# A change to a kernel

A Trainium2 kernel in raw Bass. Each change is traced through the code before it is run; then its result is given, and at the end why.

## The inputs

From the reference program:

~~~python
D_MODEL = 1024
BATCH = 1
SEQ = 512
DEPTH = 2
GRID_W = 64
CTX_LEN = 256
D_SSM = 512
D_FNET = 512
SSM_GROUP = 16
N_SSM_GROUPS = D_SSM // SSM_GROUP
STATE = 64
N_FNET_HEADS = 4
FNET_HEAD = D_FNET // N_FNET_HEADS
D_FF = 2816
N_MOD = 9
EPS = 1e-6
DT_MIN = 1e-3
DT_MAX = 1e-1
POS_BASE = 10000.0
kernel_name = "hybrid_s5_fnet_macaron_adaln_block"
_drawn_inputs = setup_inputs
def setup_inputs(seed: int = 0) -> dict:
    key = jax.random.key(seed)
    ks = jax.random.split(key, 24)
    f32 = jnp.float32
    D = D_MODEL
    G, P, H = N_SSM_GROUPS, STATE, SSM_GROUP
    nrm = lambda k, shape, s: jax.random.normal(k, shape, f32) * s
    n_idx = jnp.arange(P, dtype=f32)
    return {
        "x": nrm(ks[0], (BATCH, SEQ, D), 1.0),
        "c": nrm(ks[1], (BATCH, D), 1.0),
        "ctx": nrm(ks[2], (BATCH, CTX_LEN, D), 1.0),
        "c_ctx": nrm(ks[3], (D,), 1.0),
        "w_ada": nrm(ks[4], (DEPTH, D, N_MOD * D), 0.5 * D ** -0.5),
        "b_ada": nrm(ks[5], (DEPTH, N_MOD * D), 0.01),
        "norm_g": 1.0 + nrm(ks[6], (DEPTH, 6, D), 0.02),
        "ffn1_gu": nrm(ks[7], (DEPTH, D, 2 * D_FF), D ** -0.5),
        "ffn1_down": nrm(ks[8], (DEPTH, D_FF, D), D_FF ** -0.5),
        "ffn2_gu": nrm(ks[9], (DEPTH, D, 2 * D_FF), D ** -0.5),
        "ffn2_down": nrm(ks[10], (DEPTH, D_FF, D), D_FF ** -0.5),
        "w_in": nrm(ks[11], (DEPTH, D, D_SSM + D_FNET), D ** -0.5),
        "w_out": nrm(ks[12], (DEPTH, D_SSM + D_FNET, D), (D_SSM + D_FNET) ** -0.5),
        "ssm_lam_re": -0.5 + nrm(ks[13], (DEPTH, 2, G, P), 0.01),
        "ssm_lam_im": math.pi * n_idx + nrm(ks[14], (DEPTH, 2, G, P), 0.01),
        "ssm_log_dt": jax.random.uniform(ks[15], (DEPTH, 2, G), f32, math.log(DT_MIN), math.log(DT_MAX)),
        "ssm_b_re": nrm(ks[16], (DEPTH, 2, G, P, H), (2 * H) ** -0.5),
        "ssm_b_im": nrm(ks[17], (DEPTH, 2, G, P, H), (2 * H) ** -0.5),
        "ssm_c_re": nrm(ks[18], (DEPTH, 2, G, H, P), 2 ** -0.5),
        "ssm_c_im": nrm(ks[19], (DEPTH, 2, G, H, P), 2 ** -0.5),
        "ssm_d": nrm(ks[20], (DEPTH, D_SSM), 1.0),
        "w_glu": nrm(ks[21], (DEPTH, D_SSM, D_SSM), D_SSM ** -0.5),
        "w_fmix": nrm(ks[22], (DEPTH, N_FNET_HEADS, FNET_HEAD, FNET_HEAD), FNET_HEAD ** -0.5),
    }
def setup_inputs(seed=0):
    import zlib
    import numpy as np
    out = dict(_drawn_inputs(seed))
    spreads = {}
    factors = {'b_ada': 3.746, 'norm_g': 4.388, 'ssm_lam_re': 8.0}
    for name, (base, spread) in spreads.items():
        noise = np.random.default_rng([zlib.crc32(name.encode()), seed]).standard_normal(out[name].shape)
        drawn = base * np.exp(spread * noise) if base else spread * noise
        out[name] = __import__('jax').numpy.asarray(drawn.astype(out[name].dtype))
    for name, factor in factors.items():
        out[name] = (out[name] * factor).astype(out[name].dtype)
    return out
~~~

## The kernel

This version passes the check below. Parts that the changes do not touch are left out, as marked.

~~~python
import math
from contextlib import ExitStack
import numpy as np
import concourse.bass as bass
from concourse import mybir
DEPTH, D, SEQ, CTX = 2, 1024, 512, 256
TOK = SEQ + CTX
FF = 2816
KC = D // 128
FC = FF // 128
NMOD = 9
EPS = 1e-6
GRID_W = 64
DS = 512
HC = DS // 128
GH = 16
NST = 64
T8 = 8
NCH = TOK // T8
CCH = CTX // T8
NPAIR = 16
LD = 2 * NPAIR
QP = NPAIR // HC
QT = 2 * QP
QG = 2 * QP
STRIP = (2 * T8 - 1) * GH
NPIV = 7
RAW_SLOTS, SPLIT_SLOTS = 4, 3
# ... lines 29 to 39 left out
def build(nc, x, c, ctx_in, c_ctx, w_ada, b_ada, norm_g, ffn1_gu, ffn1_down, ffn2_gu, ffn2_down, w_in, w_out,
# ... lines 41 to 45 left out
    def sb(name, shape, kb, dt=f32):
        return nc.alloc_sbuf_tensor_at(name, shape, dt, offset=BASE + int(kb * K))
    def sem(name):
        return stack.enter_context(nc.semaphore(name))
    def scratch(name, shape):
        return nc.dram_tensor(name, shape, f32, kind="Internal").ap()
# ... lines 52 to 102 left out
    CTr = sb("CTr", [128, LD, GH], 122)
    CTi = sb("CTi", [128, LD, GH], 124)
    BbR = sb("BbR", [128, LD, GH], 126)
    BbI = sb("BbI", [128, LD, GH], 128)
    crow = sb("crow", [128, 2, 4, 128], 130)
    V = sb("V", [128, 2, QT, 128], 130)
    brow = sb("brow", [128, 2, LD, GH], 138)
    gt = sb("gt", [128, 2, QT, 128], 138)
    W = sb("W", [128, 2, QT, 128], 146)
# ... lines 112 to 114 left out
    UP = sb("UP", [128, HC, T8, NCH], 170)
    VTm = sb("VTm", [128, 2, QT, 128], 182)
    strip = sb("strip", [16, QG, STRIP], 190)
    EG = sb("EG", [128, 2, QT, NCH], 198)
    et = sb("et", [128, 2, QT, 32], 204)
    pt = sb("pt", [128, 4, LD], 204)
    piv = sb("piv", [128, NPIV, 2, LD], 206)
    seqC = sb("seqC", [128, 4, SEQ], 24)
    ctxCS = sb("ctxCS", [128, 2, 2, CTX], 32)
    seqS = sb("seqS", [128, 4, SEQ], 48)
    CW = sb("CW", [128, HC, 2, 128], 56)
# ... lines 126 to 144 stand in the diff
    sg2 = sb("sg2", [128, 2, TOK], 186)
    ostage = sb("ostage", [128, 4, D], 24)
    ps = stack.enter_context(nc.psum_tensor("ps", [128, 8, 512], f32))
    W_d = scratch("W_d", [DEPTH, HC, 128, 2 * QT * 128])
    VT_d = scratch("VT_d", [DEPTH, HC, 128, 2 * QT * 128])
    E_d = scratch("E_d", [DEPTH, HC, 128, 2 * QT * NCH])
    strip_d = scratch("strip_d", [DEPTH, HC, 16, QG * STRIP])
    u_d = scratch("u_d", [DEPTH, HC, 128, TOK])
    y_d = scratch("y_d", [DEPTH, HC, 128, QG * NCH])
    raw_ready = [sem(f"raw_ready{i}") for i in range(RAW_SLOTS)]
    w_hi = sem("w_hi")
    w_lo = sem("w_lo")
    w_used = sem("w_used")
    dve_chain, act_chain, pool_chain = sem("dve_chain"), sem("act_chain"), sem("pool_chain")
    counts = {"dve": 0, "act": 0, "pool": 0}
    def dlink(dve, ins):
        counts["dve"] += 1
        ins.then_inc(dve_chain, 1)
    def dsync(dve):
        dve.wait_ge(dve_chain, counts["dve"])
# ... lines 165 to 169 left out
    def plink(pool, ins):
        counts["pool"] += 1
        ins.then_inc(pool_chain, 1)
        pool.wait_ge(pool_chain, counts["pool"])
# ... lines 174 to 179 left out
    NPH = FC // 2
    BODIES = (NPH - 1) // 2
    ROWS = 16 * (2 + 2 * 16)
    SET_A = 16 * (2 + T8)
    SET_C = 16 * (1 + T8)
    FFN_COUNTS = {"down_ready": (KC - 1) * NPH, "gate_read": FC, "up_read": FC, "down_read": KC * (NPH + 1),
                  "mid_hi": FC, "mid_lo": FC}
# ... lines 187 to 193 stand in the diff
    gate_read = sem("gate_read")
    up_read = sem("up_read")
    down_read = sem("down_read")
    mid_hi = sem("mid_hi")
    mid_lo = sem("mid_lo")
    sq_y = sem("sq_y")
# ... lines 200 to 225 left out
    e_store = sem("e_store")
    u_store = sem("u_store")
# ... lines 228 to 230 left out
    cw = sem("cw")
    pq_ps = sem("pq_ps")
    pq = sem("pq")
    f_ps = sem("f_ps")
    f_hi = sem("f_hi")
    f_lo = sem("f_lo")
# ... lines 237 to 243 stand in the diff
    y_back = sem("y_back")
    y_sum = sem("y_sum")
    gelu = sem("gelu")
    g_hi = sem("g_hi")
    g_lo = sem("g_lo")
    glu_ps = sem("glu_ps")
# ... lines 250 to 254 left out
    set_a = [sem("set_a0"), sem("set_a1")]
    set_c = [sem("set_c0"), sem("set_c1")]
# ... lines 257 to 265 left out
        F.tag, F.layer, F.tok0, F.ride0, F.base = tag, layer, tok0, ride0, unit
# ... lines 267 to 273 left out
        N.layer, N.k, N.tok0, N.weight = layer, k, tok0, weight
# ... lines 275 to 277 left out
        N.layer, N.k, N.tok0 = layer, k, tok0
# ... lines 279 to 281 left out
        M = Section("mix", MIX_COUNTS)
        M.tag, M.layer, M.base = tag, layer, unit
        unit += 8 + 2 + 8
        M.late = [unit + 2]
        M.tok0 = CTX if layer == DEPTH - 1 else 0
        M.c0 = M.tok0 // T8
# ... lines 288 to 311 left out
    def halves(tok0):
        return [(CTX, SEQ)] if tok0 else [(0, TOK // 2), (TOK // 2, TOK // 2)]
# ... lines 314 to 317 left out
    def load_unit(sp, i, r, F_base, src):
        n = F_base + i
        if n >= RAW_SLOTS:
            sp.wait_ge(w_lo, n - RAW_SLOTS + 1 + 12 * r)
        dst = raw[:, n % RAW_SLOTS, :]
        if len(src.shape) == 3:
            dst = dst.rearrange("p (k c) -> p k c", k=src.shape[1])
        sp.dma_start(dst, src).then_inc(raw_ready[n % RAW_SLOTS], 16)
    def split_hi(act, n, r=0):
# ... lines 327 to 329 left out
        if n >= SPLIT_SLOTS:
            act.wait_ge(w_used, n - SPLIT_SLOTS + 1 + 12 * r)
        nc.scalar.activation(wH[:, n % SPLIT_SLOTS, :], raw[:, n % RAW_SLOTS, :], ACT.Copy).then_inc(w_hi, 1)
    def split_lo(dve, n, r=0):
# ... lines 334 to 336 left out
        nc.vector.tensor_tensor(wL[:, n % SPLIT_SLOTS, :], raw[:, n % RAW_SLOTS, :],
                                wH[:, n % SPLIT_SLOTS, :].bitcast(f32), ALU.subtract).then_inc(w_lo, 1)
    def three(pairs, dst, first, last):
        n = 0
        for wh, wl, xh, xl in pairs:
            for a, b in ((wh, xh), (wh, xl), (wl, xh)):
                ins = nc.tensor.matmul(dst, a, b, start=first and n == 0, stop=last and n == 3 * len(pairs) - 1)
                n += 1
        return ins
    def project(tok0, slot, wpairs, xh, xl, shift=0):
        for i, (t0, w) in enumerate(halves(tok0)):
            t0 -= shift
            ins = three([(a, b, xh[:, k, t0:t0 + w], xl[:, k, t0:t0 + w]) for k, (a, b) in enumerate(wpairs)],
                        ps[:, 2 * slot + i, 0:w], True, True)
        return ins
    def wtile(n, cols=128):
        s = n % SPLIT_SLOTS
        return (wH[:, s, :].rearrange("p (k c) -> p k c", c=cols), wL[:, s, :].rearrange("p (k c) -> p k c", c=cols))
    def first_groups(pe, base, count, pre):
        pe.wait_ge(w_lo, base + count)
        for k in range(KC):
            pe.wait_ge(h_lo, KC * pre.nth + k + 1)
            for u in range(count):
                wh, wl = wtile(base + u)
# ... lines 361 to 363 left out
                if k == KC - 1:
                    ins.then_inc(w_used, 1)
# ... lines 366 to 381 left out
    def ada_dma(pool, R, r, layer, ride_in_layer):
        if R >= 2:
            pool.wait_ge(ada_used, R - 1 + 4 * r)
        src = w_ada[layer].rearrange("(k p) n -> p k n", p=128)
        pool.dma_start(adaW[:, R % 2, :, :],
                       src[:, :, bass.ds(ride_in_layer * (RIDE * 128), RIDE * 128)]).then_inc(ada_ready[R % 2], 16)
# ... lines 388 to 406 left out
    def ada_turn(pe, R, r, bank, col):
        pe.wait_ge(ada_rows, R + 1 + 4 * r)
        nc.tensor.transpose(ps[:, bank, col:col + 128], modrow[:], ident[:]).then_inc(ada_turned, 1)
# ... lines 410 to 423 left out
    def ffn_tensor(pe, F, pre):
        def gate_up(i, r, j, later, ride, units=(0, 1)):
            for u in units:
# ... lines 427 to 436 left out
                pe.wait_ge(w_lo, n + 1 + 12 * r)
                wh, wl = wtile(n)
                project(F.tok0, 2 * j + u, [(wh[:, k, :], wl[:, k, :]) for k in range(KC)], hH, hL)\
                    .then_inc(w_used, 1)
        def down(i, r, p, last):
            n = F.base + i
            pe.wait_ge(w_lo, n + 2 + 12 * r)
# ... lines 444 to 459 left out
            ins.then_inc(w_used, 2)
# ... lines 461 to 478 left out
    def ffn_scalar(act, F, N):
        def gate(i, r, f, ride):
            act.wait_ge(w_used, F.base + i + 1 + 12 * r)
# ... lines 482 to 489 left out
        def up(i, r, f):
            act.wait_ge(up_read, F.n0["up_read"] + f + 1 + 4 * r)
            nc.scalar.activation(midH[:, f % 4, F.tok0:TOK], midF[:, f % 2, F.tok0:TOK], ACT.Copy).then_inc(mid_hi, 1)
# ... lines 493 to 509 left out
    def ffn_vector(dve, F):
        for m in range(KC):
            nc.vector.memset(yT[:, m, F.tok0:TOK], 0.0).then_inc(down_read, 1)
        def up(i, r, f):
            dve.wait_ge(w_used, F.base + i + 1 + 12 * r)
# ... lines 515 to 522 left out
            nc.vector.tensor_tensor(midL[:, f % 4, F.tok0:TOK], midF[:, f % 2, F.tok0:TOK],
                                    midH[:, f % 4, F.tok0:TOK].bitcast(f32), ALU.subtract).then_inc(mid_lo, 1)
        def down(i, r, p):
            for m in range(KC):
                if m < KC - 1:
                    dve.wait_ge(down_ready, F.n0["down_ready"] + 7 * p + m + 1 + 14 * r)
                else:
                    dve.wait_ge(w_used, F.base + i + 2 + 12 * r)
                dve.wait_ge(down_read, F.n0["down_read"] + 8 * p + m + 1 + 16 * r)
                nc.vector.tensor_tensor(sb_pair(yT[:, m, :], F.tok0), ps_pair(m % 4, F.tok0),
                                        sb_pair(yT[:, m, :], F.tok0), ALU.add).then_inc(down_read, 1)
# ... lines 534 to 585 left out
    def spread_matmuls(pe, bank_ctx, bank_lat, tok0):
        for b in range(tok0 // 128, TOK // 128):
            bank, col = (bank_ctx, b * 128) if b < 2 else (bank_lat, b * 128 - CTX)
# ... lines 589 to 603 left out
    def root(act, bank, tok0, nth, ready, done):
        b = tok0 // 128
        act.wait_ge(ready, nth + 1)
        nc.scalar.activation(sumsq[:, b:6], ps[:, bank, b:6], ACT.Sqrt, bias=ones[:, 1:2], scale=1.0 / D).then_inc(done, 1)
# ... lines 608 to 619 left out
        for t0, t1, v in token_segments(N.tok0):
# ... lines 621 to 689 left out
    def quarter_scratch(t, layer, q, n):
        return t[layer, q].rearrange("p (a t c) -> p a t c", a=2, t=QT, c=n)
    def mix_sync(sp, M, pre):
# ... lines 693 to 700 left out
        sp.wait_ge(w_used, M.base)
        for i, (bt, ct) in enumerate(((b_re, c_re), (b_im, c_im))):
            sp.dma_start(brow[:, i], bt[l].rearrange("d (q g) p h -> (g p) (d q) h", g=2)).then_inc(rows, 16)
            cv = ct[l].rearrange("d (a b g) h p -> b h (d a) g p", a=2, b=8, g=2)
            for b in range(8):
                for g in range(2):
                    sp.dma_start(crow[b * GH:(b + 1) * GH, i, :, g * NST:(g + 1) * NST], cv[b, :, :, g, :])\
# ... lines 708 to 711 left out
        sp.dma_start(fmixW[:], w_fmix[l].rearrange("n p d -> p n d")).then_inc(fmix_in, 16)
        sp.dma_start(headDft[:], dft_head).then_inc(fmix_in, 16)
        for i in range(RAW_SLOTS + 2, 12):
            load_unit(sp, i, 0, M.base, units[i])
        sp.wait_ge(w_used, M.base + 8)
        sp.dma_start(seqC[:], dft_lat[0]).then_inc(dft, 16)
# ... lines 718 to 764 stand in the diff
        tt = nc.gpsimd.tensor_tensor
        plink(pool, nc.gpsimd.tensor_copy(piv[:, 0, 0, :], P8R[:, l * LD:(l + 1) * LD]))
        plink(pool, nc.gpsimd.tensor_copy(piv[:, 0, 1, :], P8I[:, l * LD:(l + 1) * LD]))
        for i in range(NPIV - 1):
            a, b, na, nb = piv[:, i, 0, :], piv[:, i, 1, :], piv[:, i + 1, 0, :], piv[:, i + 1, 1, :]
            plink(pool, tt(pt[:, 0], a, a, ALU.mult))
            plink(pool, tt(pt[:, 1], b, b, ALU.mult))
            plink(pool, tt(pt[:, 2], pt[:, 0], pt[:, 1], ALU.subtract))
            plink(pool, tt(pt[:, 0], a, b, ALU.mult))
            plink(pool, tt(pt[:, 3], pt[:, 0], pt[:, 0], ALU.add))
            plink(pool, tt(pt[:, 0], pt[:, 2], pt[:, 2], ALU.mult))
            plink(pool, tt(pt[:, 1], pt[:, 3], pt[:, 3], ALU.mult))
            plink(pool, tt(pt[:, 0], pt[:, 0], pt[:, 1], ALU.add))
            plink(pool, nc.gpsimd.tensor_scalar(pt[:, 0], pt[:, 0], -0.5, 1.5, ALU.mult, ALU.add))
            plink(pool, tt(na, pt[:, 2], pt[:, 0], ALU.mult))
            plink(pool, tt(nb, pt[:, 3], pt[:, 0], ALU.mult))
# ... lines 781 to 805 stand in the diff
        for i in range(2):
            for a in range(4):
                ins = nc.tensor.transpose(ps[:, 4 + i, a * 128:(a + 1) * 128], crow[:, i, a, :], ident[:])
        ins.then_inc(ct_ps, 1)
        first_groups(pe, M.base, 2, pre)
        def proj(m):
            pe.wait_ge(proj_read, M.n0["proj_read"] + m - 1)
            pe.wait_ge(w_lo, M.base + m + 1)
            wh, wl = wtile(M.base + m)
            project(tok0 if m >= HC else 0, m % 2, [(wh[:, k, :], wl[:, k, :]) for k in range(KC)], hH, hL)\
                .then_inc(w_used, 1)
        def matrices(q):
# ... lines 818 to 822 left out
            for a in range(2):
                for t in range(QT):
                    bank, col = 4 + 2 * a + t // 4, (t % 4) * 128
                    ins = nc.tensor.transpose(ps[:, bank, col:col + 128], V[:, a, t, :], ident[:])
# ... lines 827 to 829 left out
            for g2 in range(2):
                rows = slice(g2 * NST, (g2 + 1) * NST)
                for p in range(QP):
                    bank, col = 4 + 2 * g2 + p // 2, (p % 2) * STRIP
                    fwd, bwd = q * QP + p, NPAIR + q * QP + p
                    parts = [(col + T8 * GH, col + STRIP, [(BbR, fwd, W[rows, 0, p, 0:112]), (BbI, fwd, W[rows, 1, p, 0:112])]),
                             (col, col + 112, [(BbR, bwd, W[rows, 0, QP + p, 16:128]), (BbI, bwd, W[rows, 1, QP + p, 16:128])]),
                             (col + 112, col + 128, [(BbR, fwd, CTr[rows, fwd, :]), (BbI, fwd, CTi[rows, fwd, :]),
# ... lines 838 to 850 left out
        for n in range(HC):
            for a in range(2):
                col = (n % 2) * 256 + a * 128
                ins = nc.tensor.matmul(ps[:, n // 2, col:col + 128], headDft[:, a, :], fmixW[:, n, :], start=True, stop=True)
# ... lines 855 to 858 left out
        def channels(n):
            if n:
                pe.wait_ge(pq, M.n0["pq"] + n)
            for b in range(b0, 6):
                i = b - b0
                ins = nc.tensor.matmul(ps[:, 2 + i // 2, (i % 2) * 256:(i % 2) * 256 + 256],
                                       XF[:, n, b * 128:(b + 1) * 128], CW[:, n].rearrange("p a d -> p (a d)"),
                                       start=True, stop=True)
            ins.then_inc(pq_ps, 1)
        def tokens(n):
            pe.wait_ge(pq, M.n0["pq"] + n + 1)
            if n == 0:
                pe.wait_ge(dft, M.n0["dft"] + 48)
            if n >= 2:
                pe.wait_ge(f_lo, M.n0["f_lo"] + n - 1)
            bl, bc = (5, 6) if n % 2 == 0 else (7, 0)
            for v, bank, w, blocks in ((LAT, bl, SEQ, range(2, 6)), (CTXV, bc, CTX, range(b0, 2))):
                todo = [(b, a) for b in blocks for a in range(2)]
                for k, (b, a) in enumerate(todo):
                    if v == LAT:
                        rhs = (seqC, seqS)[a][:, b - 2, :]
                    else:
# ... lines 881 to 910 stand in the diff
                rows = slice(g2 * NST, (g2 + 1) * NST)
# ... lines 912 to 936 stand in the diff
                pe.wait_ge(o_read, M.n0["o_read"] + m - 3)
            n = M.base + 10 + m
            pe.wait_ge(w_lo, n + 1)
            wh, wl = wtile(n)
            project(tok0, m % 4, [(wh[:, k, :], wl[:, k, :]) for k in range(KC)], hH, hL).then_inc(w_used, 1)
    def mix_scalar(act, M, N):
        l, tok0, c0 = M.layer, M.tok0, M.c0
        T = TOK - tok0
        act.wait_ge(ct_ps, M.n0["ct_ps"] + 1)
        nc.scalar.activation(CTr[:].rearrange("p t h -> p (t h)"), ps[:, 4, :], ACT.Copy)
        nc.scalar.activation(CTi[:].rearrange("p t h -> p (t h)"), ps[:, 5, :], ACT.Copy, scale=-1.0)\
            .then_inc(ct, 1)
        def proj(m):
            act.wait_ge(w_used, M.base + m + 1)
            if m < HC:
                half = NCH // 2
                for h in range(2):
                    ins = nc.scalar.activation(UP[:, m, :, h * half:(h + 1) * half].rearrange("p t c -> p c t"),
                                               ps[:, 2 * (m % 2) + h, 0:TOK // 2].rearrange("p (c t) -> p c t", t=T8),
                                               ACT.Copy)
                ins.then_inc(proj_read, 1)
                act.wait_ge(proj_read, M.n0["proj_read"] + m + 1)
                act.dma_start(u_d[l, m].rearrange("p (t c) -> p t c", t=T8), UP[:, m]).then_inc(u_store, 16)
            else:
                nc.scalar.activation(sb_pair(XF[:, m - HC, :], tok0), ps_pair(m % 2, tok0), ACT.Copy)\
                    .then_inc(proj_read, 1)
            split_hi(act, M.base + m + 3)
        for q in range(HC):
# ... lines 965 to 969 left out
            nc.scalar.activation(VTm[:].rearrange("p a t c -> p (a t c)"), ps[:, 4:8, :].rearrange("p b c -> p (b c)"),
                                 ACT.Copy).then_inc(vt, 1)
            act.wait_ge(vt, M.n0["vt"] + q + 1)
            act.dma_start(quarter_scratch(VT_d, l, q, 128), VTm[:]).then_inc(gen_store, 16)
            act.wait_ge(w_made, M.n0["w_made"] + q + 1)
            act.dma_start(quarter_scratch(W_d, l, q, 128), W[:]).then_inc(gen_store, 16)
            act.wait_ge(tz_ps, M.n0["tz_ps"] + q + 1)
            for g2 in range(2):
                for a in range(2):
                    g0 = 4 * a + g2
                    ins = nc.scalar.activation(strip[:, g0:g0 + 3:2, :],
                                               ps[0:GH, 4 + 2 * g2 + a, 0:2 * STRIP].rearrange("p (b c) -> p b c", b=2),
                                               ACT.Copy)
            ins.then_inc(strip_taken, 1)
            act.wait_ge(strip_taken, M.n0["strip_taken"] + q + 1)
            act.dma_start(strip_d[l, q].rearrange("p (g c) -> p g c", g=QG), strip[:]).then_inc(gen_store, 16)
        act.wait_ge(cw_ps, M.n0["cw_ps"] + 1)
        nc.scalar.activation(CW[:].rearrange("p n a d -> p (n a d)"), ps[:, 0:2, :].rearrange("p b c -> p (b c)"),
                             ACT.Copy).then_inc(cw, 1)
# ... lines 989 to 991 left out
        for n in range(HC):
            act.wait_ge(f_ps, M.n0["f_ps"] + n + 1)
            for t0, t1, v in token_segments(tok0):
                ins = nc.scalar.activation(hH[:, HC + n, t0:t1], fbanks(n)[v], ACT.Copy)
            ins.then_inc(f_hi, 1)
        def take_y(q):
# ... lines 998 to 1021 stand in the diff
            else:
                act.wait_ge(w_used, M.base + 9 + m // 2)
            if m >= 2:
                act.wait_ge(gated, M.n0["gated"] + m - 1)
            dst = sg2[:, m % 2, 0:T]
            if not tok0:
                dst = dst.rearrange("p (h w) -> p h w", h=2)
            nc.scalar.activation(dst, ps_pair(m, tok0), ACT.Sigmoid).then_inc(sig, 1)
        def cat(m):
            act.wait_ge(gated, M.n0["gated"] + m + 1)
            nc.scalar.activation(by_chunk(hH, m, tok0), zt[:, m % 2, 0:T].rearrange("p (t c) -> p t c", t=T8), ACT.Copy)\
# ... lines 1033 to 1044 left out
    def by_chunk(t, m, tok0):
        return t[:, m, tok0:TOK].rearrange("p (c t) -> p t c", t=T8)
    def mix_vector(dve, M, pre):
        l, tok0, c0 = M.layer, M.tok0, M.c0
        T = TOK - tok0
        tt, stt = nc.vector.tensor_tensor, nc.vector.scalar_tensor_tensor
        L0 = l * LD
        dve.wait_ge(rows, M.n0["rows"] + ROWS)
        fr, fi = (x[:, L0:L0 + LD].unsqueeze(2).broadcast_to([128, LD, GH]) for x in (cfR, cfI))
# ... lines 1054 to 1069 left out
        def state_in(q):
# ... lines 1071 to 1073 left out
            for d, (k0, k1) in enumerate(((T8 - 1, 0), (0, T8 - 1))):
                t0 = d * NPAIR + q * QP
                br, bi = four(BbR, t0), four(BbI, t0)
                pr, pi = powers(LkR, k0, k1, t0), powers(LkI, k0, k1, t0)
# ... lines 1078 to 1087 left out
        def state_out(q):
# ... lines 1089 to 1092 left out
            for d, (k0, k1) in enumerate(((1, T8), (T8, 1))):
                t0 = d * NPAIR + q * QP
                cr, ci = four(CTr, t0), four(CTi, t0)
                pr, pi = powers(LkR, k0, k1, t0), powers(LkI, k0, k1, t0)
                for x, y, o, op in ((cr, ci, 0, ALU.add), (ci, cr, 1, ALU.subtract)):
                    dsync(dve)
                    dlink(dve, tt(tiles(gt, 0, d), x, pr, ALU.mult))
                    dlink(dve, tt(tiles(gt, 1, d), y, pi, ALU.mult))
                    dsync(dve)
# ... lines 1102 to 1104 left out
                    else:
                        dlink(dve, ins)
# ... lines 1107 to 1111 left out
        dve.wait_ge(u_store, M.n0["u_store"] + 16 * HC)
        nb = 6 - tok0 // 128
        def channels(n):
            dve.wait_ge(pq_ps, M.n0["pq_ps"] + n + 1)
            if n >= 2:
                dve.wait_ge(f_ps, M.n0["f_ps"] + n - 1)
            nc.vector.tensor_copy(PQ[:, n % 2, 6 - nb:6].rearrange("p b a d -> p (b a d)"),
                                  ps[:, 2:2 + nb // 2, :].rearrange("p b c -> p (b c)")).then_inc(pq, 1)
        def fourier_rest(n):
            bl, bc = (5, 6) if n % 2 == 0 else (7, 0)
            dve.wait_ge(f_hi, M.n0["f_hi"] + n + 1)
            for t0, t1, v in token_segments(tok0):
# ... lines 1124 to 1135 stand in the diff
                dve.wait_ge(states, M.n0["states"] + q)
            if q == 0:
# ... lines 1138 to 1146 stand in the diff
                    ins = tt(o[:, ts, j0:j1], src[a], e, ALU.mult)
                    last = d == 1 and j0 == CCH and o is zd
                    if last:
                        ins.then_inc(b_read, 1)
                    else:
                        dlink(dve, ins)
            dsync(dve)
            dve.wait_ge(b_read, M.n0["b_read"] + q + 1)
            dlink(dve, tt(za[:], za[:], zb[:], ALU.add))
            dlink(dve, tt(zc[:], zc[:], zd[:], ALU.subtract))
            dsync(dve)
            for t in range(QT):
# ... lines 1159 to 1198 stand in the diff
                dve.wait_ge(cat_hi, M.n0["cat_hi"] + m - 1)
                dve.wait_ge(cat_lo, M.n0["cat_lo"] + m - 1)
            tt(zt[:, m % 2, 0:T], G[:, m, 0:T], sg2[:, m % 2, 0:T], ALU.mult).then_inc(gated, 1)
        def cat_rest(m):
            dve.wait_ge(cat_hi, M.n0["cat_hi"] + m + 1)
            tt(by_chunk(hL, m, tok0), zt[:, m % 2, 0:T].rearrange("p (t c) -> p t c", t=T8),
               by_chunk(hH, m, tok0).bitcast(f32), ALU.subtract).then_inc(cat_lo, 1)
# ... lines 1206 to 1212 left out
        for m in range(KC):
            dve.wait_ge(w_used, M.base + 11 + m)
# ... lines 1215 to 1243 left out
    def start_tensor(pe):
# ... lines 1245 to 1255 left out
        for m in range(KC):
# ... lines 1257 to 1259 left out
            for b in range(6):
                bank, col = (2 * (m % 2), b * 128) if b < 2 else (2 * (m % 2) + 1, b * 128 - CTX)
# ... lines 1262 to 1274 left out
    def start_scalar(act):
# ... lines 1276 to 1278 left out
        nc.scalar.activation(lamT[:].rearrange("p a c -> p (a c)"), ps[:, 6, 0:256], ACT.Copy).then_inc(s_lam, 1)
        nc.scalar.activation(gT[:], ps[:, 6, 256:352], ACT.Copy).then_inc(s_parT, 1)
        nc.scalar.activation(adaB[:].rearrange("p (l m) -> p l m", l=DEPTH),
                             ps[:, 7, 0:256].rearrange("p (l m) -> p l m", l=DEPTH)[:, :, 0:72], ACT.Copy).then_inc(s_parT, 1)
        nc.scalar.activation(skipD[:], ps[:, 6, 400:408], ACT.Copy).then_inc(s_parT, 1)
# ... lines 1284 to 1287 left out
        nc.scalar.activation(r8[:], lamT[:, 1, 0:64], ACT.Exp, scale=float(T8)).then_inc(s_trig, 1)
# ... lines 1289 to 1291 left out
        for m in range(KC):
            act.wait_ge(s_xps, m + 1)
            nc.scalar.activation(xT[:, m, 0:CTX], ps[:, 2 * (m % 2), 0:CTX], ACT.Copy).then_inc(s_xctx, 1)
# ... lines 1295 to 1300 left out
    def start_vector(dve):
        tt, ts_, stt = nc.vector.tensor_tensor, nc.vector.tensor_scalar, nc.vector.scalar_tensor_tensor
        dve.wait_ge(s_exp, 1)
        tt(prow[:, 5, :].rearrange("p (g s) -> p g s", g=2), prow[:, 0, :].rearrange("p (g s) -> p g s", g=2),
           pdt[:, 2:4].unsqueeze(2).broadcast_to([128, 2, NST]), ALU.mult).then_inc(s_dt, 1)
# ... lines 1306 to 1316 left out
        for m in range(KC):
# ... lines 1318 to 1325 left out
            tt(xT[:, m, CTX:TOK].rearrange("p (r c) -> p r c", c=GRID_W),
               ps[:, 2 * (m % 2) + 1, 0:SEQ].rearrange("p (r c) -> p r c", c=GRID_W), pos, ALU.add).then_inc(s_xlat, 1)
        dve.wait_ge(s_trig, 4)
        mag, sn, sh, cs = lt[:, 0, :], lt[:, 3, :], lt[:, 4, :], lt[:, 5, :]
        t0, t1, t2, t3 = (lt[:, 6 + i, :] for i in range(4))
# ... lines 1331 to 1371 left out
    def end_tensor(pe, N):
        wait_x(pe, N, POOL_CHUNKS[-1])
        wait_x(pe, N, DVE_CHUNKS[-1])
        for b in range(4):
            if b >= 2:
                pe.wait_ge(s_ocp, b - 1)
            for m in range(KC):
                bank = 4 + 2 * (b % 2) + m // 4
# ... lines 1380 to 1382 left out
    def end_scalar(act, N):
        for b in range(4):
            act.wait_ge(s_ops, b + 1)
            bank = 4 + 2 * (b % 2)
            nc.scalar.activation(ostage[:, b, :], ps[:, bank:bank + 2, :].rearrange("p b c -> p (b c)"), ACT.Copy)\
                .then_inc(s_ocp, 1)
    def end_sync(sp):
# ... lines 1390 to 1393 left out
        for M in (M0, M1):
            sp.wait_ge(u_store, M.n0["u_store"] + 16 * HC)
            sp.wait_ge(gen_store, M.n0["gen_store"] + 48 * HC)
            sp.wait_ge(e_store, M.n0["e_store"] + 16 * HC)
            sp.wait_ge(y_store, M.n0["y_store"] + 16 * HC)
# ... lines 1399 to 1470 left out
def kernel(**inputs):
# ... lines 1472 to 1476 left out
    for name in _INS + list(tables):
        a = np.ascontiguousarray(inputs[name]) if name in _INS else tables[name]
        arrays[f"in_{name}_dram"] = a
        args.append(nc.dram_tensor(f"in_{name}_dram", a.shape, mybir.dt.from_np(a.dtype), kind="ExternalInput").ap())
    args.append(nc.dram_tensor("out_0_dram", (1, SEQ, D), f32, kind="ExternalOutput").ap())
# ... lines 1482 to 1484 left out
~~~

## The check

Each version is built for the chip and then run in the instruction-level simulator with its race detector on. The run must end, and the outputs must be finite and agree with the reference within bounds. A version can fail by a data race, a semaphore race, a deadlock, NaN or inf, wrong values, a read of memory that it has not written, or a refusal by the build. The simulator fills memory that was never written with NaN and refuses most reads of bytes that still belong to an earlier tile.

## Change 1, to the kernel above

~~~diff
--- before.py
+++ after.py
@@ -126,19 +126,17 @@
     PQ = sb("PQ", [128, 2, 6, 2, 128], 170)
     UP2 = sb("UP2", [128, HC, T8, NCH], 24)
     G = sb("G", [128, HC, TOK], 48)
-    Ws, VTs, Tz, Es = [], [], [], []
-    for s in range(2):
-        o = 122 + 26 * s
-        Ws.append(sb(f"Ws{s}", [128, 2, QT, 128], o))
-        VTs.append(sb(f"VTs{s}", [128, 2, QT, 128], o + 8))
-        Tz.append(sb(f"Tz{s}", [128, QG, 128], o + 16))
-        Es.append(sb(f"Es{s}", [128, 2, QT, NCH], o + 20))
-    UC = sb("UC", [128, 2, QG, NCH], 174)
-    za, zb, zc, zd = (sb(n, [128, QT, NCH], 180 + 3 * i) for i, n in enumerate(["za", "zb", "zc", "zd"]))
-    SR = sb("SR", [128, QT, NCH], 192)
-    SI = sb("SI", [128, QT, NCH], 195)
-    YC = sb("YC", [128, QG, NCH], 198)
-    YP = sb("YP", [128, TOK], 201)
+    Ws = [sb("Ws0", [128, 2, QT, 128], 122), sb("Ws1", [128, 2, QT, 128], 162)]
+    VTs = [sb("VTs0", [128, 2, QT, 128], 130), sb("VTs1", [128, 2, QT, 128], 154)]
+    Tz = [sb("Tz0", [128, QG, 128], 138), sb("Tz1", [128, QG, 128], 176)]
+    Es = [sb("Es0", [128, 2, QT, NCH], 142), sb("Es1", [128, 2, QT, NCH], 148)]
+    UC = [sb(f"UC{q}", [128, QG, NCH], kb) for q, kb in enumerate((204, 170, 173, 57))]
+    zp = sb("zp", [128, QT, NCH], 180)
+    za, zb, zc, zd = (sb(n, [128, QT, NCH], 183 + 3 * i) for i, n in enumerate(["za", "zb", "zc", "zd"]))
+    SR = sb("SR", [128, QT, NCH], 195)
+    SI = sb("SI", [128, QT, NCH], 198)
+    YC = sb("YC", [128, QG, NCH], 201)
+    YP = sb("YP", [128, TOK], 204)
     gH = sb("gH", [128, HC, TOK], 122, f32r)
     gL = sb("gL", [128, HC, TOK], 134, f32r)
     zt = sb("zt", [128, 2, TOK], 180)
@@ -187,7 +185,7 @@
     MIX_COUNTS = {"proj_read": 8, "rows": ROWS, "fmix_in": 32, "ct_ps": 1, "ct": 1, "v_made": HC, "w_made": HC, "vt_ps": HC, "vt": HC,
                   "tz_ps": HC, "strip_taken": HC, "e_store": 16 * HC, "u_store": 16 * HC, "gen_store": 48 * HC, "dft": 48,
                   "cw_ps": 1, "cw": 1, "pq_ps": HC, "pq": HC, "f_ps": HC, "f_hi": HC, "f_lo": HC, "u_back": 16,
-                  "b_ps": HC, "b_read": HC, "states": HC, "y_ps": HC, "y_taken": HC, "y_store": 16 * HC, "y_back": 16 * QG * HC,
+                  "b_ps": HC, "b_read": HC, "scanned": HC, "states": HC, "states_im": HC - 1, "y_ps": HC, "y_taken": HC, "y_store": 16 * HC, "y_back": 16 * QG * HC,
                   "y_sum": HC, "gelu": HC, "g_hi": HC, "g_lo": HC, "glu_ps": 2, "sig": HC, "gated": HC, "cat_hi": HC,
                   "cat_lo": HC, "o_read": 8, "set_a": 2 * SET_A, "set_c": 2 * SET_C}
     down_ready = sem("down_ready")
@@ -237,7 +235,9 @@
     u_back = sem("u_back")
     b_ps = sem("b_ps")
     b_read = sem("b_read")
+    scanned = sem("scanned")
     states = sem("states")
+    states_im = sem("states_im")
     y_ps = sem("y_ps")
     y_taken = sem("y_taken")
     y_store = sem("y_store")
@@ -718,47 +718,57 @@
         sp.dma_start(seqS[:], dft_lat[1]).then_inc(dft, 16)
         sp.dma_start(ctxCS[:], dft_ctx).then_inc(dft, 16)
         sp.wait_ge(gen_store, M.n0["gen_store"] + 16 * 3 * HC)
+        sp.wait_ge(u_store, M.n0["u_store"] + 16 * HC)
         sp.wait_ge(e_store, M.n0["e_store"] + 16 * HC)
-        def load_set(q):
-            s = q % 2
-            sp.dma_start(VTs[s][:], quarter_scratch(VT_d, l, q, 128)).then_inc(set_a[s], 16)
-            sp.dma_start(Es[s][:], quarter_scratch(E_d, l, q, NCH)).then_inc(set_a[s], 16)
-            sp.dma_start(Ws[s][:], quarter_scratch(W_d, l, q, 128)).then_inc(set_c[s], 16)
+        def load_states(q):
+            sp.dma_start(VTs[q % 2][:], quarter_scratch(VT_d, l, q, 128)).then_inc(set_a[q % 2], 16)
+        def load_phases(q):
+            sp.dma_start(Es[q % 2][:], quarter_scratch(E_d, l, q, NCH)).then_inc(set_a[q % 2], 16)
+        def load_chunks(q):
+            uv = u_d[l, q].rearrange("(g h) (t c) -> t h g c", g=QG, t=T8)
+            for t in range(T8):
+                sp.dma_start(UC[q][t * GH:(t + 1) * GH, :, :], uv[t]).then_inc(set_a[q % 2], 16)
+        def load_w(q):
+            sp.dma_start(Ws[q % 2][:], quarter_scratch(W_d, l, q, 128)).then_inc(set_c[q % 2], 16)
+        def load_toeplitz(q):
             sv = strip_d[l, q].rearrange("h (g w) -> h g w", w=STRIP)
             for t in range(T8):
-                sp.dma_start(Tz[s][t * GH:(t + 1) * GH, :, :], sv[:, :, (T8 - 1 - t) * GH:(T8 - 1 - t) * GH + 128])\
-                    .then_inc(set_c[s], 16)
-        def load_chunks(q):
-            s = q % 2
-            uv = u_d[l, q].rearrange("(g h) (t c) -> t h g c", g=QG, t=T8)
-            for t in range(T8):
-                sp.dma_start(UC[t * GH:(t + 1) * GH, s, :, :], uv[t]).then_inc(set_a[s], 16)
-        load_set(0)
-        sp.wait_ge(u_store, M.n0["u_store"] + 16 * HC)
+                sp.dma_start(Tz[q % 2][t * GH:(t + 1) * GH, :, :], sv[:, :, (T8 - 1 - t) * GH:(T8 - 1 - t) * GH + 128])\
+                    .then_inc(set_c[q % 2], 16)
+        load_chunks(0)
+        load_states(0)
+        load_phases(0)
+        load_w(0)
+        load_toeplitz(0)
+        sp.wait_ge(pq, M.n0["pq"] + HC)
+        load_phases(1)
+        load_states(1)
+        load_w(1)
+        sp.wait_ge(f_ps, M.n0["f_ps"] + HC - 1)
+        load_chunks(1)
         sp.wait_ge(f_ps, M.n0["f_ps"] + HC)
-        load_chunks(0)
-        load_set(1)
-        load_chunks(1)
+        load_toeplitz(1)
+        load_chunks(2)
+        load_states(2)
         sp.dma_start(UP2[:], u_d[l].rearrange("m p (t c) -> p m t c", t=T8)).then_inc(u_back, 16)
-        for q in range(HC):
-            if q + 2 < HC:
-                sp.wait_ge(y_ps, M.n0["y_ps"] + q + 1)
-                sp.wait_ge(states, M.n0["states"] + q + 1)
-                load_set(q + 2)
-                load_chunks(q + 2)
-            sp.wait_ge(y_taken, M.n0["y_taken"] + q + 1)
-            yv = y_d[l, q].rearrange("p (g c) -> p g c", g=QG)
-            sp.dma_start(yv[:, :, M.c0:NCH], YC[:, :, M.c0:NCH]).then_inc(y_store, 16)
-            sp.wait_ge(y_store, M.n0["y_store"] + 16 * (q + 1))
-            if q >= 1:
-                sp.wait_ge(gelu, M.n0["gelu"] + q)
-            yv = y_d[l, q].rearrange("(t h) (g c) -> g h t c", t=T8, g=QG)
-            nch = NCH - M.c0
-            for g in range(QG):
-                sp.dma_start(YP[g * GH:(g + 1) * GH, 0:T8 * nch].rearrange("h (t c) -> h t c", t=T8),
-                             yv[g][:, :, M.c0:NCH]).then_inc(y_back, 16)
+        for q in range(2, HC):
+            if q > 2:
+                sp.wait_ge(b_ps, M.n0["b_ps"] + q - 1)
+                load_states(q)
+                load_chunks(q)
+            sp.wait_ge(states, M.n0["states"] + q - 1)
+            if q > 2:
+                sp.wait_ge(states_im, M.n0["states_im"] + q - 2)
+            load_phases(q)
+            sp.wait_ge(y_ps, M.n0["y_ps"] + q - 1)
+            load_w(q)
+            load_toeplitz(q)
         for i in range(12, 18):
             load_unit(sp, i, 0, M.base, units[i])
+    STATE_SEGS = ((0, 0, NCH - 1, slice(1, NCH)), (1, 0, CCH - 1, slice(CCH - 2, None, -1)),
+                  (1, CCH - 1, NCH - 1, slice(NCH - 1, CCH - 1, -1)))
+    def state_bank(q):
+        return 0 if q else 1
     def mix_pool(pool, M, pre):
         l = M.layer
         pool.wait_ge(h_lo, KC * pre.nth + KC)
@@ -781,25 +791,39 @@
         for q in range(HC):
             if q:
                 pool.wait_ge(e_store, M.n0["e_store"] + 16 * q)
-            for d in range(2):
-                plink(pool, nc.gpsimd.memset(EG[:, 0, d * QP:(d + 1) * QP, 0:1], 1.0))
-                plink(pool, nc.gpsimd.memset(EG[:, 1, d * QP:(d + 1) * QP, 0:1], 0.0))
+            plink(pool, nc.gpsimd.memset(EG[:, 0, :, 0:1], 1.0))
+            plink(pool, nc.gpsimd.memset(EG[:, 1, :, 0:1], 0.0))
             for i in range(NPIV):
                 n = 1 << i
                 w = min(n, NCH - n)
-                for d in range(2):
-                    ts = slice(d * QP, (d + 1) * QP)
-                    er, ei = EG[:, 0, ts, 0:w], EG[:, 1, ts, 0:w]
-                    pr, pi = (piv[:, i, j, d * NPAIR + q * QP:d * NPAIR + (q + 1) * QP].unsqueeze(2)
-                              .broadcast_to([128, QP, w]) for j in range(2))
-                    a, b = et[:, 0, ts, 0:w], et[:, 1, ts, 0:w]
-                    plink(pool, tt(a, er, pr, ALU.mult))
-                    plink(pool, tt(b, ei, pi, ALU.mult))
-                    plink(pool, tt(EG[:, 0, ts, n:n + w], a, b, ALU.subtract))
-                    plink(pool, tt(a, er, pi, ALU.mult))
-                    plink(pool, tt(b, ei, pr, ALU.mult))
-                    plink(pool, tt(EG[:, 1, ts, n:n + w], a, b, ALU.add))
+                def both(x):
+                    return x.rearrange("p (d t) c -> p d t c", d=2)
+                er, ei = both(EG[:, 0, :, 0:w]), both(EG[:, 1, :, 0:w])
+                pr, pi = (piv[:, i, j, :].rearrange("p (d g) -> p d g", d=2)[:, :, q * QP:(q + 1) * QP].unsqueeze(3)
+                          .broadcast_to([128, 2, QP, w]) for j in range(2))
+                a, b = both(et[:, 0, :, 0:w]), both(et[:, 1, :, 0:w])
+                plink(pool, tt(a, er, pr, ALU.mult))
+                plink(pool, tt(b, ei, pi, ALU.mult))
+                plink(pool, tt(both(EG[:, 0, :, n:n + w]), a, b, ALU.subtract))
+                plink(pool, tt(a, er, pi, ALU.mult))
+                plink(pool, tt(b, ei, pr, ALU.mult))
+                plink(pool, tt(both(EG[:, 1, :, n:n + w]), a, b, ALU.add))
             pool.dma_start(quarter_scratch(E_d, l, q, NCH), EG[:]).then_inc(e_store, 16)
+        for q in range(1, HC):
+            pool.wait_ge(scanned, M.n0["scanned"] + q + 1)
+            pool.wait_ge(y_ps, M.n0["y_ps"] + q)
+            e = Es[q % 2]
+            for d, j0, j1, cols in STATE_SEGS:
+                ts = slice(d * QP, (d + 1) * QP)
+                plink(pool, tt(SI[:, ts, cols], zd[:, ts, j0:j1], e[:, 0, ts, j0:j1], ALU.mult))
+            plink(pool, tt(zp[:], zb[:], e[:, 1], ALU.mult))
+            for d, j0, j1, cols in STATE_SEGS:
+                ts = slice(d * QP, (d + 1) * QP)
+                ins = tt(SI[:, ts, cols], SI[:, ts, cols], zp[:, ts, j0:j1], ALU.add)
+                if d == 1 and j0:
+                    ins.then_inc(states_im, 1)
+                else:
+                    plink(pool, ins)
     def mix_tensor(pe, M, pre):
         l, tok0 = M.layer, M.tok0
         pe.wait_ge(rows, M.n0["rows"] + ROWS)
@@ -881,30 +905,27 @@
                         rhs = ctxCS[:, a, b, :]
                     ins = nc.tensor.matmul(ps[:, bank, 0:w], PQ[:, n % 2, b, a, :], rhs, start=k == 0, stop=k == len(todo) - 1)
             ins.then_inc(f_ps, 1)
-        channels(0)
-        for n in range(HC):
-            if n + 1 < HC:
-                channels(n + 1)
-            tokens(n)
         def state_inputs(q):
             s = q % 2
             pe.wait_ge(set_a[s], M.n0["set_a"] + SET_A * (q // 2 + 1))
             if q:
                 pe.wait_ge(b_read, M.n0["b_read"] + q)
-            else:
+            if q == 1:
                 pe.wait_ge(f_lo, M.n0["f_lo"] + HC)
             for a in range(2):
                 for t in range(QT):
                     for g2 in range(2):
                         rows = slice(g2 * NST, (g2 + 1) * NST)
-                        bank, col = 2 * a + t // QP, (t % QP) * NCH
+                        bank, col = state_bank(q) + 2 * a + t // QP, (t % QP) * NCH
                         ins = nc.tensor.matmul(ps[rows, bank, col:col + NCH], VTs[s][:, a, t, rows],
-                                               UC[:, s, 2 * (t % QP) + g2, :], start=True, stop=True)
+                                               UC[q][:, 2 * (t % QP) + g2, :], start=True, stop=True)
             ins.then_inc(b_ps, 1)
         def outputs(q):
             s, c0 = q % 2, M.c0
             pe.wait_ge(set_c[s], M.n0["set_c"] + SET_C * (q // 2 + 1))
             pe.wait_ge(states, M.n0["states"] + q + 1)
+            if q:
+                pe.wait_ge(states_im, M.n0["states_im"] + q)
             if q >= 2:
                 pe.wait_ge(y_taken, M.n0["y_taken"] + q - 1)
             for g2 in range(2):
@@ -912,25 +933,39 @@
                 bank = 4 + 2 * (q % 2) + g2
                 for p in range(QP):
                     dst = ps[:, bank, p * NCH + c0:(p + 1) * NCH]
-                    nc.tensor.matmul(dst, Tz[s][:, 2 * p + g2, :], UC[:, s, 2 * p + g2, c0:NCH], start=True, stop=False)
+                    nc.tensor.matmul(dst, Tz[s][:, 2 * p + g2, :], UC[q][:, 2 * p + g2, c0:NCH], start=True, stop=False)
                     for d in range(2):
                         t = d * QP + p
                         nc.tensor.matmul(dst, Ws[s][rows, 0, t, :], SR[rows, t, c0:NCH], start=False, stop=False)
                         ins = nc.tensor.matmul(dst, Ws[s][rows, 1, t, :], SI[rows, t, c0:NCH], start=False, stop=d == 1)
             ins.then_inc(y_ps, 1)
+        channels(0)
+        channels(1)
+        tokens(0)
+        channels(2)
+        tokens(1)
+        pe.wait_ge(pq, M.n0["pq"] + 3)
         state_inputs(0)
+        tokens(2)
+        pe.wait_ge(b_read, M.n0["b_read"] + 1)
+        channels(3)
+        tokens(3)
         for q in range(HC):
             if q + 1 < HC:
                 state_inputs(q + 1)
             outputs(q)
-        pe.wait_ge(g_lo, M.n0["g_lo"] + HC)
-        for m in range(HC):
-            n = M.base + 8 + m // 2
-            pe.wait_ge(w_lo, n + 1)
-            wh, wl = wtile(n, 256)
-            cols = slice((m % 2) * 128, (m % 2) * 128 + 128)
-            ins = project(tok0, m, [(wh[:, k, cols], wl[:, k, cols]) for k in range(HC)], gH, gL, shift=tok0)
-            ins.then_inc(w_used if m % 2 else glu_ps, 1)
+        pe.wait_ge(w_lo, M.base + 10)
+        for k in range(HC):
+            pe.wait_ge(g_lo, M.n0["g_lo"] + k + 1)
+            for m in range(HC):
+                wh, wl = wtile(M.base + 8 + m // 2, 256)
+                cols = slice((m % 2) * 128, (m % 2) * 128 + 128)
+                for i, (t0, w) in enumerate(halves(tok0)):
+                    t0 -= tok0
+                    ins = three([(wh[:, k, cols], wl[:, k, cols], gH[:, k, t0:t0 + w], gL[:, k, t0:t0 + w])],
+                                ps[:, 2 * m + i, 0:w], k == 0, k == HC - 1)
+                if k == HC - 1:
+                    ins.then_inc(w_used if m % 2 else glu_ps, 1)
         pe.wait_ge(cat_lo, M.n0["cat_lo"] + HC)
         for m in range(KC):
             if m >= 4:
@@ -998,24 +1033,34 @@
             act.wait_ge(y_ps, M.n0["y_ps"] + q + 1)
             if q:
                 act.wait_ge(y_store, M.n0["y_store"] + 16 * q)
-            else:
-                act.wait_ge(e_store, M.n0["e_store"] + 16 * HC)
             for g2 in range(2):
                 ins = nc.scalar.activation(YC[:, g2::2, c0:NCH],
                                            ps[:, 4 + 2 * (q % 2) + g2, 0:QP * NCH]
                                            .rearrange("p (a c) -> p a c", a=QP)[:, :, c0:NCH], ACT.Copy)
             ins.then_inc(y_taken, 1)
+            act.wait_ge(y_taken, M.n0["y_taken"] + q + 1)
+            act.dma_start(y_d[l, q].rearrange("p (g c) -> p g c", g=QG)[:, :, c0:NCH], YC[:, :, c0:NCH])\
+                .then_inc(y_store, 16)
+            act.wait_ge(y_store, M.n0["y_store"] + 16 * (q + 1))
+            if q:
+                act.wait_ge(gelu, M.n0["gelu"] + q)
+            yv = y_d[l, q].rearrange("(t h) (g c) -> g h t c", t=T8, g=QG)
+            for g in range(QG):
+                act.dma_start(YP[g * GH:(g + 1) * GH, 0:T].rearrange("h (t c) -> h t c", t=T8),
+                              yv[g][:, :, c0:NCH]).then_inc(y_back, 16)
         def do_gelu(q):
             act.wait_ge(y_sum, M.n0["y_sum"] + q + 1)
             nc.scalar.activation(G[:, q, 0:T], YP[:, 0:T], ACT.Gelu_apprx_tanh).then_inc(gelu, 1)
-        take_y(0)
+        def round_g(q):
+            act.wait_ge(gelu, M.n0["gelu"] + q + 1)
+            nc.scalar.activation(gH[:, q, 0:T], G[:, q, 0:T], ACT.Copy).then_inc(g_hi, 1)
         for q in range(HC):
-            if q + 1 < HC:
-                take_y(q + 1)
+            take_y(q)
+            if q == HC - 1:
+                for i in range(HC - 1):
+                    round_g(i)
             do_gelu(q)
-        act.wait_ge(gelu, M.n0["gelu"] + HC)
-        for m in range(HC):
-            nc.scalar.activation(gH[:, m, 0:T], G[:, m, 0:T], ACT.Copy).then_inc(g_hi, 1)
+        round_g(HC - 1)
         def gate(m):
             if m % 2 == 0:
                 act.wait_ge(glu_ps, M.n0["glu_ps"] + m // 2 + 1)
@@ -1124,12 +1169,7 @@
                 src = ps[:, bl, 0:SEQ] if v == LAT else ps[:, bc, 0:CTX]
                 ins = tt(hL[:, HC + n, t0:t1], src, hH[:, HC + n, t0:t1].bitcast(f32), ALU.subtract)
             ins.then_inc(f_lo, 1)
-        channels(0)
-        for n in range(HC):
-            if n + 1 < HC:
-                channels(n + 1)
-            fourier_rest(n)
-        def rotate(q):
+        def turn(q):
             s = q % 2
             dve.wait_ge(b_ps, M.n0["b_ps"] + q + 1)
             if q:
@@ -1138,9 +1178,12 @@
                 for x in (SR, SI):
                     nc.vector.memset(x[:, 0:QP, 0:1], 0.0)
                     dlink(dve, nc.vector.memset(x[:, QP:QT, CCH - 1:CCH], 0.0))
+            if q >= 2:
+                dve.wait_ge(states_im, M.n0["states_im"] + q - 1)
             segs = [(0, 0, NCH, slice(0, NCH)), (1, 0, CCH, slice(CCH - 1, None, -1)), (1, CCH, NCH, slice(NCH - 1, CCH - 1, -1))]
             for d, j0, j1, cols in segs:
-                src = [ps[:, 2 * a + d, 0:QP * NCH].rearrange("p (t c) -> p t c", c=NCH)[:, :, cols] for a in range(2)]
+                src = [ps[:, state_bank(q) + 2 * a + d, 0:QP * NCH].rearrange("p (t c) -> p t c", c=NCH)[:, :, cols]
+                       for a in range(2)]
                 ts = slice(d * QP, (d + 1) * QP)
                 er, ei = Es[s][:, 0, ts, j0:j1], Es[s][:, 1, ts, j0:j1]
                 for o, a, e in ((za, 0, er), (zb, 1, ei), (zc, 1, er), (zd, 0, ei)):
@@ -1159,40 +1202,58 @@
                 col = L0 + (t // QP) * NPAIR + q * QP + t % QP
                 decay = r8[:, col:col + 1].broadcast_to([128, NCH])
                 dlink(dve, nc.vector.tensor_tensor_scan(zb[:, t, :], decay, za[:, t, :], 0.0, ALU.mult, ALU.add))
-                dlink(dve, nc.vector.tensor_tensor_scan(zd[:, t, :], decay, zc[:, t, :], 0.0, ALU.mult, ALU.add))
-            if q:
+                ins = nc.vector.tensor_tensor_scan(zd[:, t, :], decay, zc[:, t, :], 0.0, ALU.mult, ALU.add)
+                if t < QT - 1:
+                    dlink(dve, ins)
+                else:
+                    ins.then_inc(scanned, 1)
+        def turn_back(q, o, x, y, op, last):
+            s = q % 2
+            dve.wait_ge(scanned, M.n0["scanned"] + q + 1)
+            if q and o is SR:
                 dve.wait_ge(y_ps, M.n0["y_ps"] + q)
             dsync(dve)
-            outs = [(0, 0, NCH - 1, slice(1, NCH)), (1, 0, CCH - 1, slice(CCH - 2, None, -1)),
-                    (1, CCH - 1, NCH - 1, slice(NCH - 1, CCH - 1, -1))]
-            for o, x, y, op in ((SR, zb, zd, ALU.subtract), (SI, zd, zb, ALU.add)):
-                dsync(dve)
-                dlink(dve, tt(za[:], x[:], Es[s][:, 0], ALU.mult))
-                dlink(dve, tt(zc[:], y[:], Es[s][:, 1], ALU.mult))
-                dsync(dve)
-                for d, j0, j1, cols in outs:
-                    ts = slice(d * QP, (d + 1) * QP)
-                    ins = tt(o[:, ts, cols], za[:, ts, j0:j1], zc[:, ts, j0:j1], op)
-                    if o is SI and d == 1 and j0:
-                        ins.then_inc(states, 1)
-                    else:
-                        dlink(dve, ins)
+            dlink(dve, tt(za[:], x[:], Es[s][:, 0], ALU.mult))
+            dlink(dve, tt(zc[:], y[:], Es[s][:, 1], ALU.mult))
+            dsync(dve)
+            for d, j0, j1, cols in STATE_SEGS:
+                ts = slice(d * QP, (d + 1) * QP)
+                ins = tt(o[:, ts, cols], za[:, ts, j0:j1], zc[:, ts, j0:j1], op)
+                if last and d == 1 and j0:
+                    ins.then_inc(states, 1)
+                else:
+                    dlink(dve, ins)
         def skip(q):
-            nch = NCH - c0
             if q == 0:
                 dve.wait_ge(u_back, M.n0["u_back"] + 16)
             dve.wait_ge(y_back, M.n0["y_back"] + 16 * QG * (q + 1))
             yp = YP[:, 0:T].rearrange("p (t c) -> p t c", t=T8)
             stt(yp, UP2[:, q, :, c0:NCH], skipD[:, l * HC + q:l * HC + q + 1], yp, ALU.mult, ALU.add)\
                 .then_inc(y_sum, 1)
-        rotate(0)
-        for q in range(HC):
-            if q + 1 < HC:
-                rotate(q + 1)
-            skip(q)
-        for m in range(HC):
+        channels(0)
+        channels(1)
+        fourier_rest(0)
+        channels(2)
+        fourier_rest(1)
+        turn(0)
+        turn_back(0, SR, zb, zd, ALU.subtract, False)
+        channels(3)
+        fourier_rest(2)
+        turn_back(0, SI, zd, zb, ALU.add, True)
+        fourier_rest(3)
+        for q in range(1, HC):
+            turn(q)
+            if q >= 2:
+                skip(q - 2)
+            turn_back(q, SR, zb, zd, ALU.subtract, True)
+        skip(HC - 2)
+        def rest_g(m):
             dve.wait_ge(g_hi, M.n0["g_hi"] + m + 1)
             tt(gL[:, m, 0:T], G[:, m, 0:T], gH[:, m, 0:T].bitcast(f32), ALU.subtract).then_inc(g_lo, 1)
+        for m in range(HC - 1):
+            rest_g(m)
+        skip(HC - 1)
+        rest_g(HC - 1)
         def times_gate(m):
             dve.wait_ge(sig, M.n0["sig"] + m + 1)
             if m >= 2:
~~~

### Trace

1. The hunks in order.
- Buffers: set 0 keeps 122-148. Es1, VTs1, Ws1 and Tz1 move to 148, 154, 162 and 176. UC becomes four 3 KiB tiles at 204, 170, 173 and 57; zp is new at 180; za..YP shift.
- Counts and semaphores: `scanned` (4) and `states_im` (3) are new.
- mix_sync: loads are split and reordered; the y traffic leaves SP.
- mix_pool: EG is built over both directions at once, and Pool makes SI for q=1..3.
- mix_tensor: state_inputs(0) runs before tokens(2), on banks 1-4; the GLU runs k-outer.
- mix_scalar: takes over the y_d traffic, with new rounding order.
- mix_vector: rotate becomes turn/turn_back, interleaved with the Fourier steps.

2. Sizes are NCH=96, QT=QG=8, QP=4. Ws and VTs are 8 KiB, Tz 4, Es 6, each UC 3, each z tile 3. Set 1 covers 148-154, 154-162, 162-170 and 176-180; UC1 is 170-173 and UC2 173-176. Then zp 180, za 183, zb 186, zc 189, zd 192, SR 195, SI 198, YC 201, YP 204-207. The old piv already ended at 207.75, so no new top is reached. The intended aliases include YP/UC0, UC3/CW/G[:,3] and UC1, UC2, Tz1/PQ.

3. Is UC0 (204-207) loaded over live et, pt or piv? `sp.wait_ge(e_store, ... 16 * HC)` precedes load_chunks(0), and the fourth E store follows every linked Pool operation on those tiles. The later YP fill sits behind `act.wait_ge(y_ps, ... + q + 1)`, so outputs(0), the last reader of UC0, has finished. Both directions are ordered.

4. PQ is 12 KiB at 170-182: slot 0 is 170-176, slot 1 176-182. UC1 loads after f_ps 3, when tokens(2), the last reader of slot 0, is done. UC2 and Tz1 load after f_ps 4, past tokens(3). The other set 1 tiles load after `pq + HC`, so all channel matmuls on XF have ended and the gen stores have drained W. XF's own address is left out; its last printed read is channels(3).

5. Is UC3 at 57-60 safe? CW (56-60) is last read by channels(3), before f_ps 4, and load_chunks(3) comes later. G[:,3] also starts at 57, but do_gelu(3) needs y_sum 4, hence y_ps 4, after outputs(3) read UC3. UP2 at 24-36 loads after f_ps 4, past the seqC and ctxCS reads.

6. Load counts: set_a gets VT, E and eight chunk pieces, 10*16=160=SET_A; set_c gets 9*16=144. For q=2, states and chunks go after f_ps 4, hence after state_inputs(0) consumed 160 on set_a[0]. E waits states 1, when both turn_backs of q=0 are done. W waits y_ps 1. For q=3, VT waits b_ps 2; E waits states 2 and states_im 1, covering both readers of Es1; W waits y_ps 2. No threshold can be met by a later quarter's increments.

7. PSUM. channels uses banks 2-4, tokens 5,6 or 7,0, CW 0,1. state_inputs(0) takes 1,2,3,4 after pq 3, so the channel banks have been copied. The reader uses `state_bank(q) + 2 * a + d`, also 1-4. channels(3) follows `b_read + 1`. state_inputs(1) uses 0-3 and waits f_lo 4, so bank 0 from tokens(3) is read; pq 4 freed 2-4. outputs(0) then writes 4,5. In layer 1, channels touches only 2,3, so is bank 4 still held by a strip copy? set_a[0] follows gen_store, and those stores follow strip_taken. That closes it.

8. Fourier deadlock test. Vector copies channels 0, 1, 2, finishes rest 0 and 1, then waits b_ps 1. PE reaches state_inputs(0) after pq 3, and set_a[0] was issued before SP waits for pq 4. turn(0) gives b_read 1, PE runs channels(3), Vector copies it, and tokens(3) needs pq 4 and f_lo 2, both reached. No cycle.

9. Scan loop. q=1: turn(1) increments scanned to 2; outputs(0) gives y_ps 1, freeing Pool and turn_back(1). turn(2) waits b_ps 3, states 2 and states_im 1; PE issues state_inputs(2) before outputs(1), so it proceeds. skip(0) needs y_back 128, which the scalar engine issues after y_ps 1. q=3: turn waits states_im 2, skip(1) needs y_back 256 after gelu 1, turn_back needs y_ps 3, and outputs(3) needs y_taken 2, states 4 and states_im 3. All arrive.

10. Can turn overwrite zb or zd under Pool? For q=2 the write follows states_im 1, the last Pool operation of q=1, whose zb and zd reads were completed through plink. Pool's SI write waits y_ps q, so PE's reads are over. turn_back writes only za and zc, which Pool does not touch. The scans before the last are in the Vector engine's FIFO, which the Trainium skill's tensor engine page calls strict, and `scanned` sits on the last engine instruction.

11. Values: Pool forms zd*E0 + zb*E1, the former SI expression. Segments are 95 columns into 1..95, 31 into 30..0, and 64 into 95..32; columns 0 and 31 hold the zero memsets. The E build doubles n=1..32 with w=n, then n=64 with w=32, which fits et's 32 columns. Its operands have three free dimensions, and all lie in SBUF, so Pool may read them. Cross-core staleness does not arise, since plink waits after each link.

12. Output path. YC is rewritten after y_store 16q, and y_d is read back only after its store. y_back batches are separated by gelu. round_g(0) follows take_y(3), thus y_ps 4, so gH and gL at 122-146 no longer collide with set 0 readers. rest_g(0..2) precedes skip(3), while the scalar engine issues the YP DMAs and round_g(0..2) before waiting y_sum 4; no cycle.

13. GLU k-outer: do interleaved groups clear each other? Each uses its own bank 2m+i, with start only at k=0; the PSUM page of the Trainium skill limits the clear to the bank. At k=3, m=0..3 increments glu_ps, w_used, glu_ps, w_used as gate expects. w_lo base+10 holds both tiles in two of three slots; base+10's split is issued in proj(7) and needs w_used base+8. Banks 6,7 were taken before g_hi 1.

14. The riskiest new access is Pool reading zb and zd while Vector goes on; `states_im + q - 1` in turn closes it. Some split and address lines are left out, leaving slight doubt. No fault was found, so the forecast is a pass.

Verdict before the run: it passes the check (chance of passing: 86 in 100).

### Result

The version passed the check.

## Why change 1 passed

A near version failed with a semaphore race:

~~~text
SemaphoreRace: SP (I-407) increments semaphore 182:set_a1 from 160 to 176 and is not ordered after PE (I-4784)'s wait for it >= 160, which can be met by SP (I-376) (incremented it to 16), SP (I-377) (incremented it to 32), SP (I-380) (incremented it to 48), SP (I-381) (incremented it to 64), SP (I-382) (incremented it to 80), SP (I-383) (incremented it to 96), SP (I-384) (incremented it to 112), SP (I-385) (incremented it to 128), SP (I-386) (incremented it to 144), SP (I-387) (incremented it to 160) and also by SP (I-377) (incremented it to 32), SP (I-380) (incremented it to 48), SP (I-381) (incremented it to 64), SP (I-382) (incremented it to 80), SP (I-383) (incremented it to 96), SP (I-3 [cut]
~~~

From that version to this one:

~~~diff
--- before.py
+++ after.py
@@ -752,9 +752,9 @@
         load_states(2)
         sp.dma_start(UP2[:], u_d[l].rearrange("m p (t c) -> p m t c", t=T8)).then_inc(u_back, 16)
-        load_chunks(3)
         for q in range(2, HC):
             if q > 2:
                 sp.wait_ge(b_ps, M.n0["b_ps"] + q - 1)
                 load_states(q)
+                load_chunks(q)
             sp.wait_ge(states, M.n0["states"] + q - 1)
             if q > 2:
~~~

UC3 has its own tile, so its memory would have allowed an early load. Its counter would not: `load_chunks(3)` adds to `set_a[1]`, where quarter 1 already needs exactly SET_A = 160 (VTs1, Es1 and eight pieces of UC1, 16 each). The near version issued those eight pieces before the loop. With quarter 1's ten loads still able to be in flight, up to 18 increments could feed PE's wait for 160 in `state_inputs(1)`, so the wait could pass with a quarter 1 tile not landed. The message shows this: SP (I-407), likely the first piece of `load_chunks(3)`, moves set_a1 from 160 to 176 and is not ordered after PE (I-4784)'s wait. The ten increments named first, I-376 to I-387, reach 160.

Here `load_chunks(q)` stands after `sp.wait_ge(b_ps, M.n0["b_ps"] + q - 1)`. For q = 3 that is b_ps 2, sent by the last matmul of `state_inputs(1)`, which follows PE's wait. The rule behind the message: an increment that a wait does not count must be ordered after that wait, or after the increments that the wait counts. The Trainium skill's DMA page gives the reason on the chip: in-flight DMAs sharing one semaphore can fill each other's count. Quarter 2 is safe on `set_a[0]` because its loads follow f_ps 4, and `tokens(3)` comes after `state_inputs(0)` on PE.

The trace in hindsight. The forecast was right. Step 6 decided it: it took 160 as the threshold, found b_ps 2 in front of quarter 3's loads, and concluded that no later quarter can meet an earlier wait. It named only VT there; the same wait covers `load_chunks(3)`.

Step 10 is false in "turn_back writes only za and zc": it also writes `o[:, ts, cols]`, which is SR, and SI as well for q = 0. The conclusion holds, since Pool writes SI from q = 1 on, after `y_ps`, and `outputs(0)` waits for the states first.

The pass settles, for the simulator, the doubts over split order and over XF's address, both resting on left-out lines, and the use of `scanned` on the last scan alone. It settles nothing about the chip.

To carry over. When a load is moved earlier because its buffer is private, check the semaphore it increments too: each increment for a later use must be ordered after the consumer's wait for the earlier one, or after the increments that this wait counts.
